# A change to a kernel

A Trainium2 kernel in Tile for eight cores. Each change is traced through the code before it is run; then its result is given, and at the end why.

## The inputs

From the reference program:

~~~python
D_MODEL = 1024
BATCH = 1
SEQ = 1024
DEPTH = 1
GRID_W = 64
CTX_LEN = 256
D_FOURIER = 256
FOURIER_GROUPS = 4
D_CONV = 256
CONV_WIDTH = 31
N_NA_HEADS = 8
NA_HEAD_DIM = 64
D_NA = N_NA_HEADS * NA_HEAD_DIM
WIN_ROWS = 8
WIN_COLS = 16
QKV_START = D_FOURIER + 2 * D_CONV
KV_START = QKV_START + D_NA
D_IN = QKV_START + 3 * D_NA
D_MIX = D_FOURIER + D_CONV + D_NA
D_FF = 4 * D_MODEL
N_MOD = 6
RMS_EPS = 1e-6
LN_EPS = 1e-5
kernel_name = "hymba_style_fourier_conformer_natten_dit"
_drawn_inputs = setup_float32
def setup_float32(seed: int = 0) -> dict:
    key = jax.random.key(0)
    ks = jax.random.split(key, 24)
    def nrm(k, shape, scale):
        return jax.random.normal(k, shape, jnp.float32) * scale
    return {
        "x": nrm(ks[0], (BATCH, SEQ, D_MODEL), 1.0),
        "c": nrm(ks[1], (BATCH, D_MODEL), 1.0),
        "ctx": nrm(ks[2], (BATCH, CTX_LEN, D_MODEL), 1.0),
        "c_ctx": nrm(ks[3], (D_MODEL,), 1.0),
        "ada_w": nrm(ks[4], (DEPTH, D_MODEL, N_MOD * D_MODEL), D_MODEL ** -0.5),
        "ada_b": nrm(ks[5], (DEPTH, N_MOD * D_MODEL), 0.02),
        "norm1_g": 1.0 + nrm(ks[6], (DEPTH, D_MODEL), 0.05),
        "norm2_g": 1.0 + nrm(ks[7], (DEPTH, D_MODEL), 0.05),
        "w_in": nrm(ks[8], (DEPTH, D_MODEL, D_IN), D_MODEL ** -0.5),
        "w_fourier": nrm(ks[9], (DEPTH, D_FOURIER, D_FOURIER), D_FOURIER ** -0.5),
        "conv_dw_w": nrm(ks[10], (DEPTH, CONV_WIDTH, D_CONV), CONV_WIDTH ** -0.5),
        "conv_dw_b": nrm(ks[11], (DEPTH, D_CONV), 0.02),
        "conv_norm_g": 1.0 + nrm(ks[12], (DEPTH, D_CONV), 0.05),
        "conv_norm_b": nrm(ks[13], (DEPTH, D_CONV), 0.02),
        "conv_pw_w": nrm(ks[14], (DEPTH, D_CONV, D_CONV), D_CONV ** -0.5),
        "conv_pw_b": nrm(ks[15], (DEPTH, D_CONV), 0.02),
        "na_rpb": nrm(ks[16], (DEPTH, N_NA_HEADS, 2 * WIN_ROWS - 1, 2 * WIN_COLS - 1), 0.1),
        "w_out": nrm(ks[17], (DEPTH, D_MIX, D_MODEL), D_MIX ** -0.5),
        "mlp_w1": nrm(ks[18], (DEPTH, D_MODEL, D_FF), D_MODEL ** -0.5),
        "mlp_w2": nrm(ks[19], (DEPTH, D_FF, D_MODEL), D_FF ** -0.5),
        "final_norm_g": 1.0 + nrm(ks[20], (D_MODEL,), 0.05),
    }
def setup_float32(seed=0):
    import zlib
    import numpy as np
    out = dict(_drawn_inputs(seed))
    spreads = {}
    factors = {'norm1_g': 3.158,
     'conv_dw_b': 8.0,
     'conv_norm_g': 5.448,
     'conv_norm_b': 27.729,
     'conv_pw_b': 21.424,
     'na_rpb': 8.0}
    for name, (base, spread) in spreads.items():
        noise = np.random.default_rng([zlib.crc32(name.encode()), seed]).standard_normal(out[name].shape)
        drawn = base * np.exp(spread * noise) if base else spread * noise
        out[name] = __import__('jax').numpy.asarray(drawn.astype(out[name].dtype))
    for name, factor in factors.items():
        out[name] = (out[name] * factor).astype(out[name].dtype)
    return out
def setup_inputs():
    return {k: jnp.asarray(v).astype(jnp.bfloat16) for k, v in setup_float32(0).items()}
~~~

## The kernel

This version passes the check below. Parts that the changes do not touch are left out, as marked.

~~~python
import numpy as np
import concourse.bass as bass
from concourse import mybir
from concourse.replica_groups import get_cc_xor_peer_info
BF = mybir.dt.bfloat16
F32 = mybir.dt.float32
ALU = mybir.AluOpType
ACTF = mybir.ActivationFunctionType
AX = mybir.AxisListType
# ... lines 10 to 15 stand in the diff
    import ml_dtypes
    return np.ascontiguousarray(a.astype(ml_dtypes.bfloat16))
def _token_of(core):
    p = np.arange(128)
    return 64 * (p % 16) + 8 * core + p // 16
# ... lines 21 to 35 left out
    for cc in range(8):
# ... lines 37 to 43 left out
        to = _token_of(core)
# ... lines 45 to 49 left out
def _masks():
    m = np.full((8, 128, 3, 8, 16), NEG)
    for core in range(8):
        for p in range(128):
            r, c = p % 16, 8 * core + p // 16
            rs = min(max(r - 4, 0), 8)
            cs = min(max(c - 8, 0), 48)
            for j in range(3):
                for k in range(8):
                    kc = 8 * (core - 1 + j) + k
                    if cs <= kc < cs + 16:
                        m[core, p, j, k, rs : rs + 8] = 0
    return _bf16(m.reshape(8 * 128, 384))
def _peer(arm, rank_from, rank_to):
    base = int(arm.logical) - int(arm.logical) % 8
    return get_cc_xor_peer_info(base + rank_from, rank_from ^ rank_to)
def _engines(info):
    return bin(info.peer_dma_mask).count("1")
def kernel(tc, ins, outs):
    nc = tc.nc
    te, ve, se, ge = nc.tensor, nc.vector, nc.scalar, nc.gpsimd
    d_ca = nc.inline_tensor(_const_a(), name="const_a")
    d_cb = nc.inline_tensor(_const_b(), name="const_b")
    d_dft = nc.inline_tensor(_dft_tables(), name="dft_tab")
    d_msk = nc.inline_tensor(_masks(), name="mask_tab")
    with (
# ... lines 76 to 82 stand in the diff
            return sb.tile(shape, dt, name=name)
        def O(shape, dt, name, at):
# ... lines 85 to 97 stand in the diff
        ada1 = O([128, 8, 256], BF, "ada1", 36864 + 4096)
        ada2 = T([128, 8, 512], BF, "ada2")
        win = O([128, 8, 2304], BF, "win", 0)
        wf = T([128, 2, 256], BF, "wf")
        wpw = T([128, 2, 256], BF, "wpw")
        w1 = T([128, 8, 2048], BF, "w1")
        dft = T([128, 8, 256], BF, "dft")
        msk = T([128, 3, 8, 16], BF, "msk")
        tbias = T([120, 8, 24], BF, "tbias")
        m1g = T([128, 8, 4], F32, "m1g")
        m2g = T([128, 8, 4], F32, "m2g")
        ctxg = T([128, 8, 256], BF, "ctxg")
        ufg = T([128, 8, 256], BF, "ufg")
        vx = T([128, 2, 1536], BF, "vx")
        kv = T([128, 1032], BF, "kv")
        kvl = T([128, 1032], BF, "kvl")
        kvr = T([128, 1032], BF, "kvr")
# ... lines 115 to 162 stand in the diff
            sems=11,
        ) as cc:
            s_m1, s_m2, s_ctx, s_uf, s_v, s_kv, s_hn, s_y0, s_y1, s_g0, s_g1 = cc.sems
# ... lines 166 to 183 stand in the diff
                    n = min(4, 31 - t0)
                    ge.tensor_tensor(
                        diag[:, b, t0 : t0 + n],
                        ident.unsqueeze(1).to_broadcast([128, n, 128]),
# ... lines 188 to 253 stand in the diff
                    te.matmul(gp_[:, b], lhsT=win[:, k, 512 + 128 * b : 640 + 128 * b], rhs=hn[:, k], start=k == 0, stop=k == 7)
            for b in range(2):
# ... lines 256 to 273 stand in the diff
                    te.matmul(kpb[b], lhsT=win[:, k, 1280 + 128 * b : 1408 + 128 * b], rhs=hnc[:, k], start=k == 0, stop=k == 7)
# ... lines 275 to 286 stand in the diff
            kvv = kv[:, 512:1032].rearrange("p (h e) -> p h e", e=65)
            ve.memset(kvv[:, :, 64:65], 1.0)
            ve.tensor_copy(kvv[:, :, 0:64], vpp[:].rearrange("p (h e) -> p h e", e=64))
            for arm in tc.SwitchCoreId([POOL], n=128):
                r = int(arm.logical) % 8
                left, right = (r - 1) % 8, (r + 1) % 8
# ... lines 293 to 308 stand in the diff
            for q in range(4):
                for k in range(0, 8, 2):
                    ld(out=w1[:, k : k + 2, 512 * q : 512 * q + 512], in_=w1v[:, k : k + 2, 512 * q : 512 * q + 512])
# ... lines 312 to 485 stand in the diff
                cc.remote_dma(hnp[:], hn2[:], remote_sem=s_hn, pid=pi.peer_pid, routing_id=pi.peer_routing_id, dma_engine_mask=pi.peer_dma_mask)
                cc.wait_inc(s_hn, _engines(_peer(arm, r ^ 1, r)), acquire=[hnp[:]])
            h1 = [O([128, 16, 128], BF, f"h1_{i}", 57344 + 4096 * i) for i in range(2)]
            for i, src in enumerate((hn2, hnp)):
                for q in range(4):
                    fpx = G([128, 4, 128])
                    for f in range(4):
                        for k in range(8):
                            te.matmul(fpx[:, f], lhsT=w1[:, k, 128 * (4 * q + f) : 128 * (4 * q + f) + 128], rhs=src[:, k], start=k == 0, stop=k == 7)
                    rl = wk.tile([128, 4, 128], BF, name="rl", tag="rl")
                    se.activation(rl[:], fpx[:], ACTF.Relu)
                    ve.tensor_tensor(h1[i][:, 4 * q : 4 * q + 4], rl[:], rl[:], ALU.mult)
            ysend = O([128, 8, 128], BF, "ysend", 57344 + 8192)
            for jj in range(2):
                yp = G([128, 4, 128])
                for j4 in range(4):
                    j = 4 * jj + j4
                    for k in range(16):
                        te.matmul(yp[:, j4], lhsT=w2[:, k, 128 * j : 128 * j + 128], rhs=h1[1][:, k], start=k == 0, stop=k == 15)
                se.copy(ysend[:, 4 * jj : 4 * jj + 4], yp[:])
                for arm in tc.SwitchCoreId([POOL], n=128):
# ... lines 507 to 509 left out
                    cc.remote_dma(yr[jj][:], ysend[:, hs], remote_sem=(s_y0, s_y1)[jj], pid=pi.peer_pid, routing_id=pi.peer_routing_id, dma_engine_mask=pi.peer_dma_mask)
            for jj in range(2):
                for arm in tc.SwitchCoreId([POOL], n=128):
                    r = int(arm.logical) % 8
                    cc.wait_inc((s_y0, s_y1)[jj], _engines(_peer(arm, r ^ 1, r)), acquire=[yr[jj][:]])
# ... lines 515 to 524 left out
            ssp_ = ps2.tile([128, 2, 512], F32, name="s", tag="s")
            fin_ = T([128, 1024], BF, "fin")
            rf_ = T([128, 1], F32, "rf")
            for t in range(2):
                tk = slice(64 * t, 64 * t + 64)
                nat, ssp = nat_[tk], ssp_[tk, 0, 0:1]
                for j in range(8):
                    yp = G([128, 64])
                    for k in range(16):
                        te.matmul(yp[:], lhsT=w2[:, k, 128 * j : 128 * j + 128], rhs=h1[0][:, k, tk], start=k == 0, stop=False)
                    te.matmul(yp[:], lhsT=ident, rhs=yr[j // 4][:, j % 4, tk], start=False, stop=True)
                    ve.scalar_tensor_tensor(h2[:, j, tk], yp[:], g2[:, j : j + 1], ht[:, j, tk], ALU.mult, ALU.add)
                    sq2 = wk.tile([128, 64], BF, name="sq2", tag="sq2")
                    se.activation(sq2[:], h2[:, j, tk], ACTF.Square)
                    flush()
                    def post(j=j, nat=nat, ssp=ssp, sq2=sq2, tk=tk):
                        te.matmul(nat[:, j // 4, 128 * (j % 4) : 128 * (j % 4) + 128], lhsT=h2[:, j, tk], rhs=fgd[:, j], start=True, stop=True)
                        te.matmul(ssp, lhsT=sq2[:], rhs=ones1k[:, 0:1], start=j == 0, stop=j == 7)
# ... lines 543 to 549 stand in the diff
                for arm in tc.SwitchCoreId([POOL], n=128):
                    r = int(arm.logical) % 8
                    if r == 0:
                        cc.wait_entry_barrier(synchronizes=[m1g[:]])
                        cc.wait_inc(sem, sum(_engines(_peer(arm, k, 0)) for k in range(1, 8)), acquire=[gath[t][:, :, :, :]])
                    else:
                        pi = _peer(arm, r, 0)
                        cc.remote_dma(gath[t][:, r].rearrange("r c f -> c r f"), fin, remote_sem=sem, pid=pi.peer_pid, routing_id=pi.peer_routing_id, dma_engine_mask=pi.peer_dma_mask)
                with tc.If(pids == 0):
# ... lines 559 to 561 left out
~~~

## The check

Each version is built for the chip and then run in the instruction-level simulator with its race detector on. The run must end, and the outputs must be finite and agree with the reference within bounds. A version can fail by a data race, a semaphore race, a deadlock, NaN or inf, wrong values, a read of memory that it has not written, or a refusal by the build. The simulator fills memory that was never written with NaN and refuses most reads of bytes that still belong to an earlier tile. Tile gives a tile its slot at its first write; tiles of one tag take their slots in the order in which the code first writes them, while other ready work may be reordered; a deadlock over slots is found when the kernel is built.

## Change 1, to the kernel above

~~~diff
--- before.py
+++ after.py
@@ -10,6 +10,8 @@
 POOL = mybir.EngineType.Pool
 GROUPS = [list(range(8))]
 NEG = -1e30
+I32 = mybir.dt.int32
+MAGIC = 1597463007
 def input_shard_spec():
     return {"ctx": (None, ("core_a", "core_b", "hbm"), None), "mlp_w1": (None, None, "hbm"), "mlp_w2": (None, "hbm", None)}
 def _bf16(a):
@@ -76,7 +78,8 @@
         tc.sbuf_pool(name="main", bufs=1) as sb,
         tc.sbuf_pool(name="overlaid", bufs=1) as ov,
         tc.sbuf_pool(name="work", bufs=2) as wk,
-        tc.psum_pool(name="pg", bufs=4) as pg,
+        tc.psum_pool(name="pg", bufs=3) as pg,
+        tc.psum_pool(name="po", bufs=1) as po,
         tc.psum_pool(name="ps", bufs=2) as ps2,
     ):
         def T(shape, dt, name):
@@ -85,13 +88,16 @@
             return ov.tile(shape, dt, name=name, offset=at)
         def G(shape, dt=F32):
             return pg.tile(shape, dt, name="g", tag="g")
+        def S():
+            return ps2.tile([128, 2, 512], F32, name="s", tag="s")
         ca = T([128, 384], BF, "ca")
         cb = T([128, 504], BF, "cb")
         ident = ca[:, 0:128]
         ones1k = ca[:, 128:256]
-        ones256 = ca[:, 256:384]
         crow = T([16, 128], BF, "crow")
-        vrow = T([80, 128], BF, "vrow")
+        vrow_a = T([56, 128], BF, "vrow_a")
+        vrow_b = T([22, 128], BF, "vrow_b")
+        dwbr = T([1, 256], BF, "dwbr")
         dwrow = T([31, 256], BF, "dwrow")
         x_nat = T([128, 1024], BF, "x_nat")
         c_nat = O([32, 1024], BF, "c_nat", 36864)
@@ -115,48 +121,45 @@
         hnp = T([128, 8, 128], BF, "hnp")
         yr = [T([128, 4, 128], BF, f"yr{i}") for i in range(2)]
         gath = [nc.dram_tensor(f"gath{t}", [16, 8, 4, 1024], BF) for t in range(2)]
+        eps6 = T([128, 1], F32, "eps6")
+        ve.memset(eps6[:], 1e-6)
+        scr = T([128, 1], F32, "scr")
+        se.activation(scr[:], eps6[:], ACTF.Tanh)
         ld = nc.sync.dma_start
-        ld(out=ca[:], in_=d_ca[:, :])
-        ld(out=crow[0:8, :], in_=ins["c"][0].rearrange("(k p) -> k p", p=128))
-        ld(out=crow[8:16, :], in_=ins["c_ctx"].rearrange("(k p) -> k p", p=128))
+        la = nc.scalar.dma_start
+        lg = nc.gpsimd.dma_start
+        la(out=ca[:], in_=d_ca[:, :])
+        la(out=crow[0:8, :], in_=ins["c"][0].rearrange("(k p) -> k p", p=128))
+        la(out=crow[8:16, :], in_=ins["c_ctx"].rearrange("(k p) -> k p", p=128))
+        pids = nc.sync.partition_id()
         pida = nc.scalar.partition_id()
-        pids = nc.sync.partition_id()
+        pidg = nc.gpsimd.partition_id()
+        pidv = nc.vector.partition_id()
         ada = ins["ada_w"][0].rearrange("(k p) f -> p k f", p=128)
         ld(out=ada1[:], in_=ada[:, :, bass.ds(pids * 256, 256)])
+        lg(out=vrow_a[0:48, :], in_=ins["ada_b"][0].rearrange("(k p) -> k p", p=128))
+        lg(out=vrow_a[48:56, :], in_=ins["norm1_g"][0].rearrange("(k p) -> k p", p=128))
         xv = ins["x"][0].rearrange("(r w) f -> w r f", w=64)
-        for c in range(8):
-            eng, pid = ((nc.scalar, pida), (nc.sync, pids))[c % 2]
-            eng.dma_start(out=x_nat[16 * c : 16 * c + 16, :], in_=xv[bass.ds(pid * 8 + c, 1), :, :].squeeze(0))
-        se.dma_start(out=c_nat[:], in_=ins["ctx"][0])
-        se.dma_start(out=dwrow[:], in_=ins["conv_dw_w"][0])
-        ge.dma_start(out=vrow[0:48, :], in_=ins["ada_b"][0].rearrange("(k p) -> k p", p=128))
-        rows = [("norm1_g", 8), ("norm2_g", 8), ("final_norm_g", 8), ("conv_dw_b", 2), ("conv_norm_g", 2), ("conv_norm_b", 2), ("conv_pw_b", 2)]
-        at = 48
-        for nm, n in rows:
-            src = ins[nm] if nm == "final_norm_g" else ins[nm][0]
-            ge.dma_start(out=vrow[at : at + n, :], in_=src.rearrange("(k p) -> k p", p=128))
-            at += n
+        for c, (eng, pid) in enumerate([(la, pida)] * 4 + [(ld, pids)] * 2 + [(lg, pidg)] * 2):
+            eng(out=x_nat[16 * c : 16 * c + 16, :], in_=xv[bass.ds(pid * 8 + c, 1), :, :].squeeze(0))
+        la(out=c_nat[:], in_=ins["ctx"][0])
+        la(out=dwrow[:], in_=ins["conv_dw_w"][0])
         winv = ins["w_in"][0].rearrange("(k p) f -> p k f", p=128)
         def load_win(a, b, step):
             for k in range(0, 8, step):
                 ld(out=win[:, k : k + step, a:b], in_=winv[:, k : k + step, a:b])
         load_win(256, 768, 1)
-        load_win(0, 256, 2)
         load_win(1280, 1792, 1)
         load_win(1792, 2304, 1)
         load_win(768, 1280, 1)
-        ld(out=cb[:], in_=d_cb[:, :])
-        rpb = ins["na_rpb"][0]
-        for c in range(8):
-            ld(out=tbias[15 * c : 15 * c + 15, :, :], in_=rpb[:, :, c : c + 24].rearrange("h d k -> d h k"))
-        ld(out=msk[:].rearrange("p j k r -> p (j k r)"), in_=d_msk[bass.ds(pids * 128, 128), :])
-        for k in range(8):
-            ld(out=ada2[:, k], in_=ada[:, k, bass.ds(pids * 512 + 2048, 512)])
+        load_win(0, 256, 2)
         ld(out=wpw[:], in_=ins["conv_pw_w"][0].rearrange("(k p) f -> p k f", p=128))
         ld(out=wf[:], in_=ins["w_fourier"][0].rearrange("(k p) f -> p k f", p=128))
         dftv = d_dft[bass.ds(pids * 128, 128), :].rearrange("p (r f) -> p r f", f=256)
         for r in range(0, 8, 2):
             ld(out=dft[:, r : r + 2], in_=dftv[:, r : r + 2])
+        for k in range(8):
+            ld(out=ada2[:, k], in_=ada[:, k, bass.ds(pids * 512 + 2048, 512)])
         with tc.collective(
             replica_groups=GROUPS,
             shared_outs=[m1g[:], m2g[:], ctxg[:], ufg[:], vx[:], kvl[:], kvr[:], hnp[:], yr[0][:], yr[1][:], gath[0][:, :, :, :], gath[1][:, :, :, :]],
@@ -166,18 +169,61 @@
             def bcast(dst, src, sem, pat, buf):
                 inc = cc.remote_dma_broadcast_einops(dst, src, remote_sem=sem, repeat=pat)
                 return lambda: cc.wait_inc(sem, inc, acquire=[buf])
-            eps6, eps5 = T([128, 1], F32, "eps6"), T([128, 1], F32, "eps5")
-            ve.memset(eps6[:], 1e-6)
-            ve.memset(eps5[:], 1e-5)
-            def sigmoid(dst, src):
-                se.activation(dst, src, ACTF.Exp, scale=-1.0)
-                ve.tensor_scalar(dst, dst, 1e30, 1.0, ALU.min, ALU.add)
-                ve.reciprocal(dst, dst)
+            def warm(n):
+                g = G([128, 384])
+                for _ in range(n):
+                    te.matmul(g[:], lhsT=ident, rhs=ca[:], start=True, stop=True)
+            def rsqrt_col(x, scale, eps, name):
+                n = x.shape[0]
+                xm, xh, y, t = (T([n, 1], F32, f"{name}_{i}") for i in range(4))
+                sh = T([n, 1], I32, f"{name}_i")
+                ve.tensor_scalar(xm[:], x, scale, eps, ALU.mult, ALU.add)
+                ve.tensor_scalar(sh[:], xm[:].bitcast(I32), 1, None, ALU.logical_shift_right)
+                ve.tensor_scalar(y[:].bitcast(I32), sh[:], -1, MAGIC, ALU.mult, ALU.add)
+                ve.tensor_scalar(xh[:], xm[:], -0.5, None, ALU.mult)
+                for _ in range(3):
+                    ve.scalar_tensor_tensor(t[:], xh[:], y[:], y[:], ALU.mult, ALU.mult)
+                    ve.scalar_tensor_tensor(y[:], t[:], 1.5, y[:], ALU.add, ALU.mult)
+                return y
+            cp = G([128, 16], BF)
+            te.transpose(cp[:], crow[:], ident[0:16, 0:16])
+            cth = T([128, 16], F32, "cth")
+            se.activation(cth[:], cp[:], ACTF.Tanh, scale=0.5)
+            csil = T([128, 2, 8], BF, "csil")
+            ve.scalar_tensor_tensor(csil[:].rearrange("p w k -> p (w k)"), cth[:], 1.0, cp[:], ALU.add, ALU.mult)
+            warm(4)
+            m1p = G([128, 4])
+            for b in range(2):
+                for k in range(8):
+                    te.matmul(m1p[:, 2 * b : 2 * b + 2], lhsT=ada1[:, k, 128 * b : 128 * b + 128], rhs=csil[:, :, k], start=k == 0, stop=k == 7)
+            m1 = T([128, 4], F32, "m1")
+            ve.tensor_scalar(m1[:], m1p[:], 0.5, None, ALU.mult)
+            wait_m1 = bcast(m1g[:], m1[:], s_m1, "R p f -> S p R f", m1g[:])
+            dump = T([128, 1024], BF, "dump")
+            ssx = T([128, 2], F32, "ssx")
+            ssc = T([32, 1], F32, "ssc")
+            se.activation(dump[:, 0:512], x_nat[:, 0:512], ACTF.Square, accum_out=ssx[:, 0:1])
+            ve.scalar_tensor_tensor(dump[:, 512:1024], x_nat[:, 512:1024], 1.0, x_nat[:, 512:1024], ALU.mult, ALU.mult, accum_out=ssx[:, 1:2])
+            dumc = T([32, 1024], BF, "dumc")
+            se.activation(dumc[:], c_nat[:], ACTF.Square, accum_out=ssc[:])
+            ve.tensor_tensor(ssx[:, 0:1], ssx[:, 0:1], ssx[:, 1:2], ALU.add)
+            rx = rsqrt_col(ssx[:, 0:1], 1.0 / 1024, 1e-6, "rx")
+            xs = T([128, 1024], BF, "xs")
+            ve.tensor_scalar(xs[:], x_nat[:], rx[:], None, ALU.mult)
+            vap = G([128, 56], BF)
+            te.transpose(vap[:], vrow_a[:], ident[0:56, 0:56])
+            vec_a = T([128, 56], F32, "vec_a")
+            ve.tensor_copy(vec_a[:], vap[:])
+            n1g = vec_a[:, 48:56]
             dwp = G([128, 2, 32], BF)
             for b in range(2):
                 te.transpose(dwp[:, b, 0:31], dwrow[:, 128 * b : 128 * b + 128], ident[0:31, 0:31])
             dww = T([128, 2, 31], BF, "dww")
-            ve.tensor_copy(dww[:], dwp[:, :, 0:31])
+            se.activation(dww[:], dwp[:, :, 0:31], ACTF.Copy, scale=0.5)
+            warm(6)
+            xp = G([128, 8, 128], BF)
+            for j in range(8):
+                te.transpose(xp[:, j], xs[:, 128 * j : 128 * j + 128], ident)
             diag = O([128, 2, 31, 128], BF, "diag", 57344)
             def build_diag(b, lo, hi):
                 for t0 in range(lo, hi, 4):
@@ -188,66 +234,32 @@
                         dww[:, b, t0 : t0 + n].unsqueeze(2).to_broadcast([128, n, 128]),
                         ALU.mult,
                     )
-            build_diag(0, 0, 12)
-            cp = G([128, 16], BF)
-            te.transpose(cp[:], crow[:], ident[0:16, 0:16])
-            cth = T([128, 16], F32, "cth")
-            sigmoid(cth[:], cp[:])
-            csil = T([128, 2, 8], BF, "csil")
-            ve.tensor_tensor(csil[:].rearrange("p w k -> p (w k)"), cth[:], cp[:], ALU.mult)
-            m1p = G([128, 4])
-            for b in range(2):
-                for k in range(8):
-                    te.matmul(m1p[:, 2 * b : 2 * b + 2], lhsT=ada1[:, k, 128 * b : 128 * b + 128], rhs=csil[:, :, k], start=k == 0, stop=k == 7)
-            m1 = T([128, 4], F32, "m1")
-            ve.tensor_copy(m1[:], m1p[:])
-            wait_m1 = bcast(m1g[:], m1[:], s_m1, "R p f -> S p R f", m1g[:])
-            vp = G([128, 80], BF)
-            te.transpose(vp[:], vrow[:], ident[0:80, 0:80])
-            vec = T([128, 80], F32, "vec")
-            ve.tensor_copy(vec[:], vp[:])
-            n1g, n2g, fg = vec[:, 48:56], vec[:, 56:64], vec[:, 64:72]
-            dwb, cng, cnb, pwb = (vec[:, 72 + 2 * i : 74 + 2 * i] for i in range(4))
-            xt = T([128, 8, 160], BF, "xt")
-            xp = G([128, 8, 128], BF)
-            for j in range(8):
-                te.transpose(xp[:, j], x_nat[:, 128 * j : 128 * j + 128], ident)
-            ve.tensor_copy(xt[:, :, 0:128], xp[:])
-            xpc = G([128, 8, 32], BF)
-            for j in range(8):
-                te.transpose(xpc[:, j], c_nat[:, 128 * j : 128 * j + 128], ident[0:32, 0:32])
-            se.copy(xt[:, :, 128:160], xpc[:])
-            def rsqrt(dst, src, eps):
-                se.activation(dst, src, ACTF.Ln, bias=eps)
-                se.activation(dst, dst, ACTF.Exp, scale=-0.5)
-            def rstd_of(src, n, name):
-                sq = wk.tile([128, 8, n], BF, name="sq", tag="sq")
-                se.activation(sq[:, 0:4], src[:, 0:4], ACTF.Square)
-                ve.tensor_tensor(sq[:, 4:8], src[:, 4:8], src[:, 4:8], ALU.mult)
-                sp = G([128, n])
-                for j in range(8):
-                    te.matmul(sp[:], lhsT=ones1k, rhs=sq[:, j], start=j == 0, stop=j == 7)
-                rs = T([128, n], F32, name)
-                rsqrt(rs[:], sp[:], eps6[:])
-                return rs
-            rx = rstd_of(xt[:], 160, "rx")
-            xr = T([128, 8, 160], BF, "xr")
-            ve.tensor_tensor(xr[:], xt[:], rx[:].unsqueeze(1).to_broadcast([128, 8, 160]), ALU.mult)
-            build_diag(0, 12, 16)
             wait_m1()
-            build_diag(0, 16, 31)
+            lg(out=cb[:], in_=d_cb[:, :])
+            rpb = ins["na_rpb"][0]
+            for c in range(8):
+                lg(out=tbias[15 * c : 15 * c + 15, :, :], in_=rpb[:, :, c : c + 24].rearrange("h d k -> d h k"))
+            lg(out=msk[:].rearrange("p j k r -> p (j k r)"), in_=d_msk[bass.ds(pidg * 128, 128), :])
+            at = 0
+            for nm, n in [("norm2_g", 8), ("conv_norm_g", 2), ("conv_norm_b", 2), ("conv_pw_b", 2), ("final_norm_g", 8)]:
+                src = ins[nm] if nm == "final_norm_g" else ins[nm][0]
+                lg(out=vrow_b[at : at + n, :], in_=src.rearrange("(k p) -> k p", p=128))
+                at += n
+            lg(out=dwbr[:], in_=ins["conv_dw_b"][:, :])
+            build_diag(0, 0, 31)
             ms1 = T([128, 16, 2], F32, "ms1")
             ve.tensor_tensor(
-                ms1[:], m1g[:].rearrange("p r (b w) -> p (r b) w", w=2), vec[:, 0:16].unsqueeze(2).to_broadcast([128, 16, 2]), ALU.add
+                ms1[:], m1g[:].rearrange("p r (b w) -> p (r b) w", w=2), vec_a[:, 0:16].unsqueeze(2).to_broadcast([128, 16, 2]), ALU.add
             )
             a1 = T([128, 8, 2], F32, "a1")
             ve.scalar_tensor_tensor(a1[:], ms1[:, 8:16], 1.0, n1g.unsqueeze(2).to_broadcast([128, 8, 2]), ALU.add, ALU.mult)
             hnc = T([128, 8, 160], BF, "hnc")
             hn = hnc[:, :, 0:128]
             for j in range(8):
-                ve.tensor_scalar(hnc[:, j, 0:128], xr[:, j, 0:128], a1[:, j, 0:1], ms1[:, j, 0:1], ALU.mult, ALU.add)
-            for j in range(8):
-                se.activation(hnc[:, j, 128:160], xr[:, j, 128:160], ACTF.Identity, bias=ms1[:, j, 1:2], scale=a1[:, j, 1:2])
+                if j % 3 == 2:
+                    se.activation(hnc[:, j, 0:128], xp[:, j], ACTF.Identity, bias=ms1[:, j, 0:1], scale=a1[:, j, 0:1])
+                else:
+                    ve.tensor_scalar(hnc[:, j, 0:128], xp[:, j], a1[:, j, 0:1], ms1[:, j, 0:1], ALU.mult, ALU.add)
             ap_, gp_ = G([128, 2, 128]), G([128, 2, 128])
             for b in range(2):
                 for k in range(8):
@@ -256,18 +268,21 @@
                 for k in range(8):
                     te.matmul(ap_[:, b], lhsT=win[:, k, 256 + 128 * b : 384 + 128 * b], rhs=hn[:, k], start=k == 0, stop=k == 7)
             gth = T([128, 2, 128], F32, "gth")
-            sigmoid(gth[:], gp_[:])
+            se.activation(gth[:], gp_[:], ACTF.Tanh, scale=0.5)
             vsend = T([128, 2, 128], BF, "vsend")
-            ve.tensor_tensor(vsend[:], gth[:], ap_[:], ALU.mult)
+            ve.scalar_tensor_tensor(vsend[:], gth[:], 1.0, ap_[:], ALU.add, ALU.mult)
             wait_v = bcast(vx[:, :, 256:1280], vsend[:], s_v, "R p b e -> S p b (R e)", vx[:])
-            up = G([128, 256])
-            for k in range(8):
-                te.matmul(up[:], lhsT=hn[:, k], rhs=win[:, k, 0:256], start=k == 0, stop=k == 7)
-            uf = T([128, 256], BF, "uf")
-            se.copy(uf[:], up[:])
-            wait_u = bcast(ufg[:], uf[:], s_uf, "R p f -> S p R f", ufg[:])
+            rc = rsqrt_col(ssc[:], 1.0 / 1024, 1e-6, "rc")
+            cxs = T([32, 1024], BF, "cxs")
+            ve.tensor_scalar(cxs[:], c_nat[:], rc[:], None, ALU.mult)
+            xpc = G([128, 8, 32], BF)
+            for j in range(8):
+                te.transpose(xpc[:, j], cxs[:, 128 * j : 128 * j + 128], ident[0:32, 0:32])
+            hct = T([128, 8, 32], F32, "hct")
+            ve.tensor_tensor(hct[:], xpc[:], a1[:, :, 1:2].to_broadcast([128, 8, 32]), ALU.mult)
+            ve.tensor_tensor(hnc[:, :, 128:160], hct[:], ms1[:, 0:8, 1:2].to_broadcast([128, 8, 32]), ALU.add)
             csend = T([128, 8, 32], BF, "csend")
-            kp = ps2.tile([128, 2, 512], F32, name="s", tag="s")
+            kp = S()
             kpb = [kp[:, b // 2, 160 * (b % 2) : 160 * (b % 2) + 160] for b in range(4)]
             for b in range(4):
                 for k in range(8):
@@ -275,12 +290,6 @@
             kpv = kp[:, :, 0:320].rearrange("p a (b t) -> p a b t", t=160)
             se.copy(kv[:, 0:512].rearrange("p (a b t) -> p a b t", a=2, b=2), kpv[:, :, :, 0:128])
             ve.tensor_copy(csend[:, 0:4].rearrange("p (a b) t -> p a b t", b=2), kpv[:, :, :, 128:160])
-            vcp = G([128, 4, 32])
-            for b in range(4):
-                for k in range(8):
-                    te.matmul(vcp[:, b], lhsT=win[:, k, 1792 + 128 * b : 1920 + 128 * b], rhs=hnc[:, k, 128:160], start=k == 0, stop=k == 7)
-            ve.tensor_copy(csend[:, 4:8], vcp[:])
-            wait_c = bcast(ctxg[:], csend[:], s_ctx, "R p b e -> S p b (R e)", ctxg[:])
             vpp = G([128, 512])
             for k in range(8):
                 te.matmul(vpp[:], lhsT=hn[:, k], rhs=win[:, k, 1792:2304], start=k == 0, stop=k == 7)
@@ -293,16 +302,53 @@
                 for dst, to in ((kvr, left), (kvl, right)):
                     pi = _peer(arm, r, to)
                     cc.remote_dma(dst[:], kv[:], remote_sem=s_kv, pid=pi.peer_pid, routing_id=pi.peer_routing_id, dma_engine_mask=pi.peer_dma_mask)
+            vcp = G([128, 4, 32])
+            for b in range(4):
+                for k in range(8):
+                    te.matmul(vcp[:, b], lhsT=win[:, k, 1792 + 128 * b : 1920 + 128 * b], rhs=hnc[:, k, 128:160], start=k == 0, stop=k == 7)
+            ve.tensor_copy(csend[:, 4:8], vcp[:])
+            wait_c = bcast(ctxg[:], csend[:], s_ctx, "R p b e -> S p b (R e)", ctxg[:])
+            build_diag(1, 0, 31)
+            bias = T([128, 8, 3, 8, 16], BF, "bias")
+            wsel = cb[0:120, 256:504].rearrange("p (c d) -> p c d", d=31)
+            sel = T([120, 16, 8, 16], BF, "sel")
+            for kr in range(16):
+                ve.tensor_copy(sel[:, kr], wsel[:, :, 15 - kr : 31 - kr])
+            def bias_rows(lo, hi):
+                for kr in range(lo, hi):
+                    bp = G([128, 8, 3, 8])
+                    te.matmul(
+                        bp[:].rearrange("p h j k -> p (h j k)"),
+                        lhsT=sel[:, kr].rearrange("p c r -> p (c r)"),
+                        rhs=tbias[:].rearrange("p h k -> p (h k)"),
+                        start=True,
+                        stop=True,
+                    )
+                    ve.tensor_tensor(bias[:, :, :, :, kr], bp[:], msk[:, :, :, kr].unsqueeze(1).to_broadcast([128, 8, 3, 8]), ALU.add)
+            bias_rows(0, 8)
             qp = G([128, 4, 128])
             for b in range(4):
                 for k in range(8):
                     te.matmul(qp[:, b], lhsT=win[:, k, 768 + 128 * b : 896 + 128 * b], rhs=hn[:, k], start=k == 0, stop=k == 7)
             qt = T([128, 4, 128], BF, "qt")
             se.activation(qt[:], qp[:], ACTF.Copy, scale=0.125)
-            build_diag(1, 0, 31)
+            bias_rows(8, 16)
+            up = G([128, 256])
+            for k in range(8):
+                te.matmul(up[:], lhsT=hn[:, k], rhs=win[:, k, 0:256], start=k == 0, stop=k == 7)
+            uf = T([128, 256], BF, "uf")
+            se.copy(uf[:], up[:])
+            wait_u = bcast(ufg[:], uf[:], s_uf, "R p f -> S p R f", ufg[:])
+            wait_v()
+            for arm in tc.SwitchCoreId([POOL], n=128):
+                r = int(arm.logical) % 8
+                tot = _engines(_peer(arm, (r - 1) % 8, r)) + _engines(_peer(arm, (r + 1) % 8, r))
+                cc.wait_inc(s_kv, tot, acquire=[kvl[:], kvr[:]])
+            wait_c()
+            wait_u()
             wout = O([128, 8, 1024], BF, "wout", 36864)
             wov = ins["w_out"][0].rearrange("(k p) f -> p k f", p=128)
-            for k in range(8):
+            for k in (2, 3, 0, 1, 4, 5, 6, 7):
                 ld(out=wout[:, k], in_=wov[:, k])
             w1v = ins["mlp_w1"][0].rearrange("(k p) f -> p k f", p=128)
             w2v = ins["mlp_w2"][0].rearrange("(k p) f -> p k f", p=128)
@@ -312,174 +358,192 @@
             w2 = O([128, 16, 1024], BF, "w2", 0)
             for k in range(16):
                 ld(out=w2[:, k], in_=w2v[:, k])
-            bias = T([128, 8, 3, 8, 16], BF, "bias")
-            wsel = cb[0:120, 256:504].rearrange("p (c d) -> p c d", d=31)
-            sel = T([120, 16, 8, 16], BF, "sel")
-            for kr in range(16):
-                ve.tensor_copy(sel[:, kr], wsel[:, :, 15 - kr : 31 - kr])
-            for kr in range(16):
-                bp = G([128, 8, 3, 8])
-                te.matmul(
-                    bp[:].rearrange("p h j k -> p (h j k)"),
-                    lhsT=sel[:, kr].rearrange("p c r -> p (c r)"),
-                    rhs=tbias[:].rearrange("p h k -> p (h k)"),
-                    start=True,
-                    stop=True,
-                )
-                ve.tensor_tensor(bias[:, :, :, :, kr], bp[:], msk[:, :, :, kr].unsqueeze(1).to_broadcast([128, 8, 3, 8]), ALU.add)
-            m2p = G([128, 4])
-            for b in range(4):
-                for k in range(8):
-                    te.matmul(m2p[:, b : b + 1], lhsT=ada2[:, k, 128 * b : 128 * b + 128], rhs=csil[:, 0, k : k + 1], start=k == 0, stop=k == 7)
-            m2 = T([128, 4], F32, "m2")
-            ve.tensor_copy(m2[:], m2p[:])
-            wait_v()
-            wait_u()
-            wait_c()
-            wait_m2 = bcast(m2g[:], m2[:], s_m2, "R p f -> S p R f", m2g[:])
-            for arm in tc.SwitchCoreId([POOL], n=128):
-                r = int(arm.logical) % 8
-                tot = _engines(_peer(arm, (r - 1) % 8, r)) + _engines(_peer(arm, (r + 1) % 8, r))
-                cc.wait_inc(s_kv, tot, acquire=[kvl[:], kvr[:]])
-            wait_m2()
-            for b in range(2):
-                vxb = vx[:, b].rearrange("p (w r) -> p w r", r=16)
-                ve.memset(vxb[:, 0:16, 0:1], 0.0)
-                ve.memset(vxb[:, 80:96, 15:16], 0.0)
-                ve.tensor_copy(vxb[:, 0:16, 1:16], vxb[:, 64:80, 0:15])
-                ve.tensor_copy(vxb[:, 80:96, 0:15], vxb[:, 16:32, 1:16])
-            vwin = T([128, 2, 608], BF, "vwin")
-            pidv = nc.vector.partition_id()
-            for b in range(2):
-                ve.tensor_copy(vwin[:, b], vx[:, b, bass.ds(pidv * 128 + 16, 608)])
-            cvp = G([128, 2, 128])
-            for b in range(2):
-                for t in range(31):
-                    te.matmul(cvp[:, b], lhsT=diag[:, b, t], rhs=vwin[:, b, 16 * t : 16 * t + 128], start=t == 0, stop=t == 30)
-            cv = T([128, 2, 128], BF, "cv")
-            for b in range(2):
-                se.activation(cv[:, b], cvp[:, b], ACTF.Identity, bias=dwb[:, b : b + 1])
-            mup = G([128, 128])
-            for b in range(2):
-                te.matmul(mup[:], lhsT=ones256, rhs=cv[:, b], start=b == 0, stop=b == 1)
-            cen = T([128, 2, 128], F32, "cen")
-            ve.tensor_tensor(cen[:], cv[:], mup[:].unsqueeze(1).to_broadcast([128, 2, 128]), ALU.subtract)
-            csq = T([128, 2, 128], BF, "csq")
-            se.activation(csq[:], cen[:], ACTF.Square)
-            vrp = G([128, 128])
-            for b in range(2):
-                te.matmul(vrp[:], lhsT=ones256, rhs=csq[:, b], start=b == 0, stop=b == 1)
-            crs = T([128, 128], F32, "crs")
-            rsqrt(crs[:], vrp[:], eps5[:])
-            ve.tensor_tensor(cen[:], cen[:], crs[:].unsqueeze(1).to_broadcast([128, 2, 128]), ALU.mult)
-            cz = T([128, 2, 128], F32, "cz")
-            cth2 = T([128, 2, 128], F32, "cth2")
-            cs = T([128, 2, 128], BF, "cs")
-            for b in range(2):
-                ve.tensor_scalar(cz[:, b], cen[:, b], cng[:, b : b + 1], cnb[:, b : b + 1], ALU.mult, ALU.add)
-            sigmoid(cth2[:], cz[:])
-            ve.tensor_tensor(cs[:], cth2[:], cz[:], ALU.mult)
-            mixt = T([128, 8, 128], BF, "mixt")
-            pwp = G([128, 2, 128])
-            for o in range(2):
-                for b in range(2):
-                    te.matmul(pwp[:, o], lhsT=wpw[:, b, 128 * o : 128 * o + 128], rhs=cs[:, b], start=b == 0, stop=b == 1)
-            for o in range(2):
-                se.activation(mixt[:, 2 + o], pwp[:, o], ACTF.Identity, bias=pwb[:, o : o + 1])
+            xt = T([128, 8, 128], BF, "xt")
+            xtp = G([128, 8, 128], BF)
+            for j in range(8):
+                te.transpose(xtp[:, j], x_nat[:, 128 * j : 128 * j + 128], ident)
+            se.copy(xt[:], xtp[:])
+            vbp = G([128, 22], BF)
+            te.transpose(vbp[:], vrow_b[:], ident[0:22, 0:22])
+            vec_b = T([128, 22], F32, "vec_b")
+            ve.tensor_copy(vec_b[:], vbp[:])
+            n2g, cng, cnb, pwb, fg = (vec_b[:, a:b] for a, b in ((0, 8), (8, 10), (10, 12), (12, 14), (14, 22)))
             fm = T([128, 2, 2, 256], BF, "fm")
             for b in range(2):
                 fmp = G([128, 2, 256])
                 for s in range(2):
                     te.matmul(fmp[:, s], lhsT=cb[:, 128 * s : 128 * s + 128], rhs=wf[:, b], start=True, stop=True)
-                se.copy(fm[:, b], fmp[:])
-            pc = T([128, 2, 256], BF, "pc")
-            fp = G([128, 2, 256])
-            for b in range(2):
-                for r in range(8):
-                    te.matmul(fp[:, b], lhsT=ufg[:, r, 128 * b : 128 * b + 128], rhs=dft[:, r], start=r == 0, stop=r == 7)
-            ve.tensor_copy(pc[:], fp[:])
-            fo = G([128, 2, 128])
-            for o in range(2):
-                n = 0
+                ve.tensor_copy(fm[:, b], fmp[:])
+            mixt = T([128, 8, 128], BF, "mixt")
+            vctx = T([128, 2, 8, 65], BF, "vctx")
+            vwin = T([128, 2, 608], BF, "vwin")
+            def conv_window():
                 for b in range(2):
-                    for s in range(2):
-                        te.matmul(fo[:, o], lhsT=fm[:, b, s, 128 * o : 128 * o + 128], rhs=pc[:, b, 128 * s : 128 * s + 128], start=n == 0, stop=n == 3)
-                        n += 1
-            se.copy(mixt[:, 0:2], fo[:])
-            vctx = T([128, 2, 8, 65], BF, "vctx")
-            vcg = G([128, 2, 4, 128], BF)
-            for t in range(2):
+                    vxb = vx[:, b].rearrange("p (w r) -> p w r", r=16)
+                    ve.memset(vxb[:, 0:16, 0:1], 0.0)
+                    ve.memset(vxb[:, 80:96, 15:16], 0.0)
+                    ve.tensor_copy(vxb[:, 0:16, 1:16], vxb[:, 64:80, 0:15])
+                    ve.tensor_copy(vxb[:, 80:96, 0:15], vxb[:, 16:32, 1:16])
+                for b in range(2):
+                    ve.tensor_copy(vwin[:, b], vx[:, b, bass.ds(pidv * 128 + 16, 608)])
+            def ctx_values():
+                vcg = G([128, 2, 4, 128], BF)
+                for t in range(2):
+                    for b in range(4):
+                        te.transpose(vcg[:, t, b], ctxg[:, 4 + b, 128 * t : 128 * t + 128], ident)
+                ve.memset(vctx[:, :, :, 64:65], 1.0)
+                ve.tensor_copy(vctx[:, :, :, 0:64], vcg[:].rearrange("p t b (h e) -> p t (b h) e", e=64))
+            onerow = T([1, 128], BF, "onerow")
+            ve.memset(onerow[:], 1.0)
+            cst = {}
+            def conv_taps():
+                cvp = G([128, 2, 128])
+                for b in range(2):
+                    te.matmul(cvp[:, b], lhsT=onerow[:], rhs=dwbr[:, 128 * b : 128 * b + 128], start=True, stop=False)
+                    for t in range(31):
+                        te.matmul(cvp[:, b], lhsT=vwin[:, b, 16 * t : 16 * t + 128], rhs=diag[:, b, t], start=False, stop=t == 30)
+                st = T([128, 6], F32, "bnst")
+                mv = T([128, 2], F32, "bnmv")
+                ve.bn_stats(st[:], cvp[:].rearrange("p b e -> p (b e)"))
+                ve.bn_aggr(mv[:], st[:])
+                rs = rsqrt_col(mv[:, 1:2], 1.0, 1e-5, "rcv")
+                zn = T([128, 2, 128], BF, "zn")
+                ve.tensor_scalar(zn[:], cvp[:], mv[:, 0:1], rs[:], ALU.subtract, ALU.mult)
+                cst["zn"] = zn
+            def conv_mid():
+                zp = G([128, 2, 128], BF)
+                for b in range(2):
+                    te.transpose(zp[:, b], cst["zn"][:, b], ident)
+                cz = T([128, 2, 128], F32, "cz")
+                cth2 = T([128, 2, 128], F32, "cth2")
+                cs = T([128, 2, 128], BF, "cs")
+                for b in range(2):
+                    ve.tensor_scalar(cz[:, b], zp[:, b], cng[:, b : b + 1], cnb[:, b : b + 1], ALU.mult, ALU.add)
+                se.activation(cth2[:], cz[:], ACTF.Tanh, scale=0.5)
+                ve.scalar_tensor_tensor(cs[:], cth2[:], 1.0, cz[:], ALU.add, ALU.mult)
+                cst["cs"] = cs
+            def conv_out():
+                pwp = G([128, 2, 128])
+                for o in range(2):
+                    for b in range(2):
+                        te.matmul(pwp[:, o], lhsT=wpw[:, b, 128 * o : 128 * o + 128], rhs=cst["cs"][:, b], start=b == 0, stop=b == 1)
+                for o in range(2):
+                    se.activation(mixt[:, 2 + o], pwp[:, o], ACTF.Identity, bias=pwb[:, o : o + 1], scale=0.5)
+            def fourier_seq():
+                pc = T([128, 2, 256], BF, "pc")
+                fp = G([128, 2, 256])
+                for b in range(2):
+                    for r in range(8):
+                        te.matmul(fp[:, b], lhsT=ufg[:, r, 128 * b : 128 * b + 128], rhs=dft[:, r], start=r == 0, stop=r == 7)
+                ve.tensor_copy(pc[:], fp[:])
+                cst["pc"] = pc
+            def fourier_out():
+                fo = G([128, 2, 128])
+                for o in range(2):
+                    n = 0
+                    for b in range(2):
+                        for s in range(2):
+                            te.matmul(fo[:, o], lhsT=fm[:, b, s, 128 * o : 128 * o + 128], rhs=cst["pc"][:, b, 128 * s : 128 * s + 128], start=n == 0, stop=n == 3)
+                            n += 1
+                ve.tensor_copy(mixt[:, 0:2], fo[:])
+            def modulation2():
+                m2p = G([128, 4])
                 for b in range(4):
-                    te.transpose(vcg[:, t, b], ctxg[:, 4 + b, 128 * t : 128 * t + 128], ident)
-            ve.memset(vctx[:, :, :, 64:65], 1.0)
-            ve.tensor_copy(vctx[:, :, :, 0:64], vcg[:].rearrange("p t b (h e) -> p t (b h) e", e=64))
+                    for k in range(8):
+                        te.matmul(m2p[:, b : b + 1], lhsT=ada2[:, k, 128 * b : 128 * b + 128], rhs=csil[:, 0, k : k + 1], start=k == 0, stop=k == 7)
+                m2 = T([128, 4], F32, "m2")
+                ve.tensor_scalar(m2[:], m2p[:], 0.5, None, ALU.mult)
+                bcast(m2g[:], m2[:], s_m2, "R p f -> S p R f", m2g[:])()
             kvw = [kvl, kv, kvr]
             o_nat = T([128, 8, 64], BF, "o_nat")
-            og = [None, None]
-            for h in range(8):
+            prs, pts, ogs = {}, {}, {}
+            def scores(h):
                 j, base = h // 2, 64 * (h % 2)
                 rows_ = slice(base, base + 64)
                 q_h = qt[rows_, j]
-                sp = ps2.tile([128, 2, 512], F32, name="s", tag="s")
+                sp = S()
                 bh = bias[:, h].rearrange("p j k r -> p (j k r)")
-                pieces = [(0, 0, kvw[0][rows_, 128 * j : 128 * j + 128], 0), (0, 128, kvw[1][rows_, 128 * j : 128 * j + 128], 128),
-                          (0, 256, kvw[2][rows_, 128 * j : 128 * j + 64], 256), (1, 0, kvw[2][rows_, 128 * j + 64 : 128 * j + 128], 320),
-                          (1, 64, ctxg[rows_, j, :], None)]
+                pieces = [(0, 0, kvw[0][rows_, 128 * j : 128 * j + 128]), (0, 128, kvw[1][rows_, 128 * j : 128 * j + 128]),
+                          (0, 256, kvw[2][rows_, 128 * j : 128 * j + 64]), (1, 0, kvw[2][rows_, 128 * j + 64 : 128 * j + 128]),
+                          (1, 64, ctxg[rows_, j, :])]
                 for bank in range(2):
                     mine = [p for p in pieces if p[0] == bank]
                     width = 320 if bank == 0 else 64
                     te.matmul(sp[:, bank, 0:width], lhsT=ident, rhs=bh[:, 320 * bank : 320 * bank + width], start=True, stop=False, skip_group_check=True)
-                    for n, (_, at_, rhs, loc) in enumerate(mine):
+                    for n, (_, at_, rhs) in enumerate(mine):
                         w = rhs.shape[-1]
                         te.matmul(sp[:, bank, at_ : at_ + w], lhsT=q_h, rhs=rhs, start=False, stop=n == len(mine) - 1, skip_group_check=True)
                 nm = wk.tile([128, 1], F32, name="nm", tag="nm")
                 ve.tensor_reduce(nm[:], sp[:, :, 0:320], AX.XY, ALU.max, negate=True)
-                pr = wk.tile([128, 640], BF, name="pr", tag="pr")
-                se.activation(pr[:].rearrange("p (b e) -> p b e", b=2), sp[:, :, 0:320], ACTF.Exp, bias=nm[:])
+                prs[h] = wk.tile([128, 640], BF, name="pr", tag="pr")
+                se.activation(prs[h][:].rearrange("p (b e) -> p b e", b=2), sp[:, :, 0:320], ACTF.Exp, bias=nm[:])
+            def turn(h):
                 tp = G([128, 5, 128], BF)
                 for b in range(5):
-                    te.transpose(tp[:, b], pr[:, 128 * b : 128 * b + 128], ident)
-                pt = wk.tile([128, 5, 128], BF, name="pt", tag="pt")
-                ve.tensor_copy(pt[:], tp[:])
+                    te.transpose(tp[:, b], prs[h][:, 128 * b : 128 * b + 128], ident)
+                pts[h] = wk.tile([128, 5, 128], BF, name="pt", tag="pt")
+                ve.tensor_copy(pts[h][:, 0:2], tp[:, 0:2])
+                se.copy(pts[h][:, 2:5], tp[:, 2:5])
+            def values(h):
                 if h % 4 == 0:
-                    og[h // 4] = G([128, 4, 65])
-                o = og[h // 4][:, h % 4]
+                    ogs[h // 4] = po.tile([128, 4, 65], F32, name="og", tag="og")
+                o = ogs[h // 4][:, h % 4]
                 for b in range(5):
-                    if b < 3:
-                        v = kvw[b][:, 512 + 65 * h : 577 + 65 * h]
-                    else:
-                        v = vctx[:, b - 3, h]
-                    te.matmul(o, lhsT=pt[:, b], rhs=v, start=b == 0, stop=b == 4)
+                    v = kvw[b][:, 512 + 65 * h : 577 + 65 * h] if b < 3 else vctx[:, b - 3, h]
+                    te.matmul(o, lhsT=pts[h][:, b], rhs=v, start=b == 0, stop=b == 4)
                 if h % 4 == 3:
-                    og_ = og[h // 4]
+                    og_ = ogs[h // 4]
                     rec = wk.tile([128, 4], F32, name="rec", tag="rec")
                     ve.reciprocal(rec[:], og_[:, :, 64])
                     ve.tensor_tensor(o_nat[:, h - 3 : h + 1], og_[:, :, 0:64], rec[:].unsqueeze(2).to_broadcast([128, 4, 64]), ALU.mult)
-            op = G([128, 4, 128], BF)
-            for b in range(4):
-                te.transpose(op[:, b], o_nat[:, 2 * b : 2 * b + 2].rearrange("p h e -> p (h e)"), ident)
-            ve.tensor_copy(mixt[:, 4:8], op[:])
+            def heads_out(g):
+                op = G([128, 2, 128], BF)
+                for b in range(2):
+                    te.transpose(op[:, b], o_nat[:, 4 * g + 2 * b : 4 * g + 2 * b + 2].rearrange("p h e -> p (h e)"), ident)
+                ve.tensor_copy(mixt[:, 4 + 2 * g : 6 + 2 * g], op[:])
+            conv_window()
+            scores(0)
+            gaps = {0: [ctx_values, conv_taps], 2: [conv_mid, fourier_seq], 3: [conv_out], 4: [fourier_out], 5: [lambda: heads_out(0)], 6: [modulation2]}
+            for h in range(8):
+                if h < 7:
+                    scores(h + 1)
+                turn(h)
+                for f in gaps.get(h, ()):
+                    f()
+                if h:
+                    values(h - 1)
+            values(7)
+            se.activation(scr[:], eps6[:], ACTF.Sqrt)
             ms2 = T([128, 32], F32, "ms2")
-            ve.tensor_tensor(ms2[:], m2g[:].rearrange("p r b -> p (r b)"), vec[:, 16:48], ALU.add)
+            ve.tensor_tensor(ms2[:], m2g[:].rearrange("p r b -> p (r b)"), vec_a[:, 16:48], ALU.add)
             g1, sh2, sc2, g2 = (ms2[:, 8 * i : 8 * i + 8] for i in range(4))
             a2 = T([128, 8], F32, "a2")
             ve.scalar_tensor_tensor(a2[:], sc2, 1.0, n2g, ALU.add, ALU.mult)
             ht = O([128, 8, 128], F32, "ht", 32768)
-            for jj in range(2):
-                pp = G([128, 4, 128])
-                for j4 in range(4):
-                    j = 4 * jj + j4
-                    for k in range(8):
-                        te.matmul(pp[:, j4], lhsT=wout[:, k, 128 * j : 128 * j + 128], rhs=mixt[:, k], start=k == 0, stop=k == 7)
-                for j4 in range(4):
-                    j = 4 * jj + j4
-                    ve.scalar_tensor_tensor(ht[:, j], pp[:, j4], g1[:, j : j + 1], xt[:, j, 0:128], ALU.mult, ALU.add)
-            rh = rstd_of(ht[:], 128, "rh")
-            hr = O([128, 8, 128], BF, "hr", 53248)
-            ve.tensor_tensor(hr[:], ht[:], rh[:].unsqueeze(1).to_broadcast([128, 8, 128]), ALU.mult)
-            hn2 = O([128, 8, 128], BF, "hn2", 55296)
-            for j in range(8):
-                ve.tensor_scalar(hn2[:, j], hr[:, j], a2[:, j : j + 1], sh2[:, j : j + 1], ALU.mult, ALU.add)
+            pp = S()
+            ppv = pp[:].rearrange("p a (b t) -> p (a b) t", t=128)
+            def project(j, ks, last):
+                for n, k in enumerate(ks):
+                    te.matmul(ppv[:, j], lhsT=wout[:, k, 128 * j : 128 * j + 128], rhs=mixt[:, k], start=k == 2 and j % 4 == 0, stop=last and k == ks[-1], skip_group_check=True)
+            for j in range(8):
+                project(j, (2, 3, 0, 1, 4, 5), False)
+            heads_out(1)
+            sqh = T([128, 8, 128], BF, "sqh")
+            sph = G([128, 128])
+            for j in range(8):
+                project(j, (6, 7), True)
+                ve.scalar_tensor_tensor(ht[:, j], ppv[:, j], g1[:, j : j + 1], xt[:, j], ALU.mult, ALU.add)
+                se.activation(sqh[:, j], ht[:, j], ACTF.Square)
+            for j in range(8):
+                te.matmul(sph[:], lhsT=ones1k, rhs=sqh[:, j], start=j == 0, stop=j == 7)
+            rh = T([128, 128], F32, "rh")
+            se.activation(rh[:], sph[:], ACTF.Sqrt, bias=eps6[:])
+            ve.reciprocal(rh[:], rh[:])
+            hr = O([128, 8, 128], F32, "hr", 53248)
+            hn2 = T([128, 8, 128], BF, "hn2")
+            for j in range(8):
+                ve.tensor_tensor(hr[:, j], ht[:, j], rh[:], ALU.mult)
+                se.activation(hn2[:, j], hr[:, j], ACTF.Identity, bias=sh2[:, j : j + 1], scale=a2[:, j : j + 1])
             for arm in tc.SwitchCoreId([POOL], n=128):
                 r = int(arm.logical) % 8
                 pi = _peer(arm, r, r ^ 1)
@@ -543,7 +607,8 @@
                     pend.append(post)
                 flush()
                 rf, fin = rf_[tk], fin_[tk]
-                rsqrt(rf, ssp, eps6[tk])
+                se.activation(rf, ssp, ACTF.Sqrt, bias=eps6[tk])
+                ve.reciprocal(rf, rf)
                 ve.tensor_scalar(fin[:, 0:512], nat[:, 0], rf, None, ALU.mult)
                 se.activation(fin[:, 512:1024], nat[:, 1], ACTF.Copy, scale=rf)
                 sem = (s_g0, s_g1)[t]
~~~

### Trace

**Step 1, hunks in order.**
- Constants: `I32` and `MAGIC` added.
- Pools: `pg` drops to 3, new `po` of 1, helper `S()`; `vrow` splits into `vrow_a`/`vrow_b`/`dwbr`; `ones256` goes.
- Loads: spread over the sync, scalar and gpsimd queues; `eps6`, `scr`, `pidg`, `pidv` come early.
- Front: `rsqrt_col`, `warm`, Tanh instead of Exp; x normalised before its transpose.
- `wait_m1` moves ahead of all of `build_diag`; context path rewritten; `uf` and `wait_u` later.
- Context V moves after the KV send; bias rows and `diag` block 1 move; waits order v, kv, c, u; `wout` order changes.
- Attention becomes a pipeline with `gaps`; convolution is token-major with `bn_stats`.
- Projection runs in two passes in one `S()` tile; `hr` becomes fp32, `hn2` moves to `main`.
- Final norm uses Sqrt and reciprocal.

**Step 2, PSUM.** Banks: `pg` 3, `po` 1, `ps` 2 tiles of 2 banks, so 3 + 1 + 4 = 8. 11 removed

**Step 3, does `pg` with 3 slots lock?** `xp` is held until the `hnc` loop; `gp_` and `ap_` take the other two slots, and both need only `hnc`, which needs `xp` and `m1g`. `xpc` then takes the slot that `xp` leaves. In the pipeline at h=0 come `tp`, `vcg`, `cvp`; each is drained by VectorE or ScalarE work that needs no later `G` tile. `og` has left this tag. No cycle.

**Step 4, the rotating tags in the head loop.** `pr` has 2 slots: `scores(0)`, `scores(1)`, then `scores(2)` at h=1 needs `prs[0]` free, which `turn(0)` did at h=0. `pt`: `turn(2)` needs `pts[0]`, last read by `values(0)` at h=1. At h=7 `turn(7)` needs `pts[5]`, read by `values(5)` at h=6. `po`: `og` for heads 4 to 7 is first written in `values(4)` at h=5; the first `og` was drained in `values(3)` at h=4. `heads_out(0)` in the gap of h=5 reads `o_nat` 0:4, complete at h=4. `vctx` is written in the gap of h=0, before `values(0)`.

**Step 5, factors of two.** sigmoid(z) = (1 + tanh(z/2))/2. `csil` carries 2·silu; `m1` and `m2` multiply by 0.5. `vsend` carries 2·GLU; `dww` is scaled by 0.5. `cs` carries 2·silu; `mixt` takes `scale=0.5` with `pwb` unscaled. Every doubling is undone once. Each of these `scalar_tensor_tensor` calls has one PSUM input.

**Step 6, `rsqrt_col`.** The shift is a raw-bit op, exact by the Trainium skill's page on DVE scalar operands. `-sh + MAGIC` is fp32, so a value near 1.06e9 rounds to a multiple of 64, and `MAGIC` itself to a multiple of 128. Does this spoil the seed? It shifts only low mantissa bits, about 1e-5 relative. The loop gives t = -0.5·x·y², y = (t + 1.5)·y, Newton's step; three trips bring a 3 % seed to fp32 level. Names `rx_*`, `rc_*`, `rcv_*` are distinct. `rc` has 32 partitions, as `ssc` and `c_nat` have.

**Step 7, sums of squares.** ScalarE fills `ssx[:, 0:1]` from columns 0:512, VectorE fills `ssx[:, 1:2]` from 512:1024 by `accum_out`, then they are added. This needs the VectorE accumulator to sum; the Trainium skill does not say which operation this form accumulates with. It remains a small risk of wrong values.

**Step 8, vectors.** `vrow_a`: 48 rows of `ada_b`, 8 of `norm1_g`; all 56 are written. `vrow_b`: 8+2+2+2+8 = 22, in the order that `vec_b` is sliced: 0:8, 8:10, 10:12, 12:14, 14:22. `dwbr` is loaded whole from `[1, 256]`. The x chunks c = 0..3, 4..5, 6..7 cover partitions 0:128, each queue with its own partition id.

**Step 9, PSUM shared by two engines.** `xp` is read by ScalarE at j = 2, 5 and VectorE elsewhere; `tp` is read by both. Two engines' reads of one bank collide, but Tile orders every same-bank pair of different engines within a tensor, which closes it.

**Step 10, convolution.** `lhsT=vwin[:, b, 16t:16t+128]` (channels × tokens) against `diag[:, b, t]` gives tokens × channels. The bias matmul with `onerow` (K=1) starts each block and t=0..30 add. Block b=1 starts after b=0 stopped, and clearing bits leaves b=0's data. `bn_stats` takes 256 values per token, the normalised axis, and `rsqrt_col` adds 1e-5. `zp` returns channels to partitions, so `cng`, `cnb` are per-partition scalars.

**Step 11, projection flags.** In `project`, start is set only at k=2 for j=0 and j=4. The j=0 start clears bank 0; j=1..3 find clear bits on their columns and overwrite, later k add. Bank 1 likewise with j=4. In the second pass (6, 7) no start occurs, so partial sums survive while VectorE reads finished columns. This is the PSUM page's first idiom. All of k=0..7 appears once, and mixt 6:8 comes from `heads_out(1)` just before the second pass.

**Step 12, overlays.** `wout` 36864–53248 replaces `c_nat` and `ada1`; their last reads (`cxs`, `m1p`) come earlier. `w2` 0–32768 follows `up`, `win`'s last reader. `hr` 53248–57344 meets `diag`'s and `h1`'s start without overlap. `ht` 32768–36864 lies between `w2` and `wout`.

**Step 13, SBUF space.** Added, in bytes: `dump`, `dumc`, `xs`, `cxs`, `sqh`, `hn2` 12288; `hct` 1024; `xt` 2048; `zn`, `dwbr` 1024; `onerow`, `vrow_b` 512; small columns about 640. Removed: `xt`, `xr` 5120; `rx` 640; the `sq` tag 5120; `cv`, `csq`, `crs` 1536; `cen` 1024; `eps5` 32. Net is about +4 KiB. The printed tiles plus 73216 for the overlay come near 209,500 of about 212,800. `h2` and `fgd` are declared in left-out lines; if both sit in `main` rather than the overlay, about 4096 more bytes would cross the limit. The total cannot be formed from the page.

**Step 14, semaphores.** Each core sends m1 and waits, sends v, kv, ctx, u, then waits v, kv, c, u; `modulation2` sends and waits m2 before the hn exchange. Each of these waits follows its own send in the same order on all cores, with one semaphore per stream and eleven still declared. `conv_window` reads `vx` after `wait_v`.

**Step 15, tail.** `rh` and `rf` become 1/sqrt(mean + 1e-6), with `eps6[tk]` on the same partitions as `ssp`. `scr` is written and never read.

**Step 16, weighing.** No certain fault was met. The remaining risks are the space in step 13 and the accumulator in step 7. The riskiest new access is the start-less accumulation in `ppv`, closed by `start=k == 2 and j % 4 == 0`. The forecast is that it passes.

Verdict before the run: it passes the check (chance of passing: 73 in 100).

### Result

The version passed the check.

## Why change 1 passed

A near version read memory that it had not written, or went out of bounds:

~~~text
concourse.bass_interp.WorkerFailure: Worker process crashed during simulation: 2 (exit code 1), 3 (exit code 1), 5 (exit code 1), 6 (exit code 1), 7 (exit code 1), 8 (exit code 1)
Worker 2 raised RuntimeError: Attempt to read data for sbuf tensor ufg_133 (id: 27) accessed memory that's uninitialized
(The other workers' errors are in this exception's `raised`, and on stderr.)
~~~

From that version to this one:

~~~diff
--- before.py
+++ after.py
@@ -346,4 +346,5 @@
                 cc.wait_inc(s_kv, tot, acquire=[kvl[:], kvr[:]])
             wait_c()
+            wait_u()
             wout = O([128, 8, 1024], BF, "wout", 36864)
             wov = ins["w_out"][0].rearrange("(k p) f -> p k f", p=128)
@@ -453,5 +454,4 @@
                 m2 = T([128, 4], F32, "m2")
                 ve.tensor_scalar(m2[:], m2p[:], 0.5, None, ALU.mult)
-                wait_u()
                 bcast(m2g[:], m2[:], s_m2, "R p f -> S p R f", m2g[:])()
             kvw = [kvl, kv, kvr]
~~~

The place where the near version broke is the Fourier input. `wait_u` ends in `cc.wait_inc(sem, inc, acquire=[buf])` with `ufg[:]` as buffer. This call executes nothing: it declares a count, and this core's reads and writes of `ufg` later in the code wait for it.

The first reader, `lhsT=ufg[:, r, 128 * b : 128 * b + 128]` in `fourier_seq`, is traced from the `gaps` entry of head 2. This version calls `wait_u()` directly after `wait_c()`, before `scores(0)` and the whole head loop, so that matmul depends on the peers' pushes.

The near version called `wait_u()` inside `modulation2`, the gap of head 6. By then `fourier_seq` was already traced, so nothing tied its read to the arrival, and the message reports `ufg_133` "accessed memory that's uninitialized". The message names the tensor but no instruction; the reader is those matmuls, as no other line between the two places of `wait_u()` reads `ufg`.

`wait_v()`, the `s_kv` declaration and `wait_c()` likewise precede the first uses of `vx`, `kvl`, `kvr` and `ctxg`. In `ppv`, the one start per bank keeps the partial sums, by the PSUM page's idiom. A simulator pass settles nothing about the chip.

The trace in hindsight. The forecast was right. Step 14 came nearest: it listed the wait for u and checked `vx`, but never checked that `fourier_seq` reads `ufg` after `wait_u()`. Step 16 named `ppv` as riskiest, while the near run failed on `ufg`.

Step 5 is false in "Each of these `scalar_tensor_tensor` calls has one PSUM input": `cs` takes `cth2` and `cz`, both SBUF, so it has none; `csil` and `vsend` have one.

Recounted, step 13's printed tiles come to about 209,536 bytes, and 4,096 more would cross the limit of about 208 KiB. The pass settles that the kernel fits, wherever the left-out `h2` and `fgd` lie. It also settles step 7's accumulator within the check's bounds.

To carry over. When a change moves a `cc.wait_inc` declaration or turns blocks into functions called later, list each acquired buffer's first read in call order and check that the declaration is traced before it.
